# A change to a kernel

A Trainium2 kernel in raw Bass. Each change is traced through the code before it is run; then its result is given, and at the end why.

## The inputs

From the reference program:

~~~python
D_MODEL = 1024
BATCH = 1
SEQ = 512
DEPTH = 1
CTX_LEN = 256
GRID_W = 64
ATTN_HEADS = 8
ATTN_KV_HEADS = 2
ATTN_GROUP = ATTN_HEADS // ATTN_KV_HEADS
HEAD_DIM = 128
ROPE_AXIS_DIM = HEAD_DIM // 2
ROPE_THETA = 10000.0
Q_BLOCK = 128
GDN_HEADS = 8
GDN_DK = 128
GDN_DV = 128
GDN_CHUNK = 64
SHORT_CONV = 3
D_FF = 2816
FFN_CONV = 3
NORM_EPS = 1e-6
ATTN_Q_W = ATTN_HEADS * HEAD_DIM
ATTN_KV_W = ATTN_KV_HEADS * HEAD_DIM
GDN_QK_W = GDN_HEADS * GDN_DK
GDN_V_W = GDN_HEADS * GDN_DV
GDN_CONV_W = 2 * GDN_QK_W + GDN_V_W
IN_SPLITS = (ATTN_KV_W, ATTN_KV_W, GDN_CONV_W, 2 * GDN_HEADS, 2 * GDN_HEADS, ATTN_Q_W, GDN_V_W, 2 * D_MODEL)
CTX_COLS = 2 * ATTN_KV_W + GDN_CONV_W + 4 * GDN_HEADS
IN_COLS = CTX_COLS + ATTN_Q_W + GDN_V_W + 2 * D_MODEL
DEPTH_2 = 2
CHUNK = 64
D_MIX = D_MODEL
POOL_WIDTH = D_MIX // 4
DIFF_WIDTH = D_MIX // 2
GLA_WIDTH = D_MIX // 4
POOL_WINDOWS = (2, 4, 8, 16)
POOL_GROUPS = len(POOL_WINDOWS)
POOL_GDIM = POOL_WIDTH // POOL_GROUPS
EPS = 1e-6
def setup_inputs(seed=0):
    out = dict(first_inputs(seed))
    for name, value in second_inputs(seed + 1).items():
        if name != "x":
            out[name + "_2"] = value
    return out
def setup_inputs(seed=0):
    import zlib
    import numpy as np
    out = dict(_drawn_inputs(seed))
    spreads = {}
    factors = {'q_norm_w': 8.0,
     'k_norm_w': 8.0,
     'gdn_norm_w': 5.855,
     'ffn_conv_b': 4.752,
     'diff_lq2_2': 5.708,
     'gla_b_gate_2': 3.51,
     'gla_norm_g_2': 3.23}
    for name, (base, spread) in spreads.items():
        noise = np.random.default_rng([zlib.crc32(name.encode()), seed]).standard_normal(out[name].shape)
        drawn = base * np.exp(spread * noise) if base else spread * noise
        out[name] = jnp.asarray(drawn.astype(out[name].dtype))
    for name, factor in factors.items():
        out[name] = (out[name] * factor).astype(out[name].dtype)
    return out
~~~

## The kernel

This version passes the check below. Parts that the changes do not touch are left out, as marked.

~~~python
from contextlib import ExitStack, nullcontext
import concourse.bass as bass
import numpy as np
from concourse import mybir
F32 = mybir.dt.float32
F32R = mybir.dt.float32r
ALU = mybir.AluOpType
ACT = mybir.ActivationFunctionType
AX_X = mybir.AxisListType.X
P = 128
D = 1024
KD = D // P
# ... lines 13 to 39 left out
    at = 0
# ... lines 41 to 49 left out
def _table_columns():
    at = 0
    for name, n in (("eps", 1), ("sel", 3), ("ones", P), ("ident", P), ("le", P), ("ge", P), ("lt", P), ("gt", P),
# ... lines 53 to 61 left out
def shape_tables():
# ... lines 63 to 68 left out
    put("le", (r <= c) * 1.0)
    put("ge", (r >= c) * 1.0)
# ... lines 71 to 107 left out
    def one(self):
        self.total += 1
        return self.sem, 1
# ... lines 111 to 113 left out
    def at(self, n):
        return self.sem, self.base + n
def build(nc, t_vecs, t_mats, t_tabs, t_rope, t_x, t_w, out):
    with ExitStack() as top:
# ... lines 118 to 151 left out
        def tab(name, i=0, n=P):
            return tabs[:, TAB[name] + i:TAB[name] + i + n]
        ident, ones = tab("ident"), tab("ones")
# ... lines 155 to 178 left out
        at = {"issued": 0, "used": 0, "hi": 0, "lo": 0}
        def stream_weights(sp, n_stage, ahead=RING, beyond=0):
            at["stage_end"] = unit_used.base + max(n_stage, 1) - (0 if ahead else 1) + beyond
            last = min(at["used"] + n_stage + ahead, len(units))
# ... lines 183 to 244 left out
        def mod_columns(g, rows, bank, turned):
            for c in range(2):
                j = 2 * g + c
                mm = nc.tensor.matmul(ps[:, bank, 2 * j:2 * j + 2], rows[:, c * P:(c + 1) * P], tab("sel", 0, 2),
                                      start=True, stop=True)
            mm.then_inc(*turned.one())
        def mod_bias(dve, a, b, bank, mod_b):
            nc.vector.tensor_tensor(mod[:, a:b, :], ps[:, bank, 2 * a:2 * b].rearrange("p (j v) -> p j v", v=2),
                                    vec("b_mod", a, b - a).unsqueeze(2).to_broadcast([P, b - a, 2]),
                                    ALU.add).then_inc(*mod_b.one())
            dve.wait_ge(*mod_b.at(1))
            c = KD if a == 0 else 4 * KD
            nc.vector.tensor_scalar(mod[:, c:c + KD, :], mod[:, c:c + KD, :], 1.0, None,
                                    ALU.add).then_inc(*mod_b.one())
        norm_in = [sig(f"norm_in{k}") for k in range(KD)]
        def stage_modulation(x, scratch, sq_scratch):
# ... lines 261 to 265 left out
            landed, tabs_in, silu_c, mod_b = sig("vecs_landed"), sig("tabs_landed"), sig("silu_c"), sig("mod_b")
            tabs_rest, cleared = sig("tabs_rest"), sig("silu_c_zero")
            rows_ok, turned = sig("mod_rows"), sig("mod_turned")
# ... lines 269 to 272 left out
            with stage_block() as block:
# ... lines 274 to 289 left out
                def _(act):
# ... lines 291 to 302 left out
                    nc.scalar.activation(root, acc[:, 0:TOK], ACT.Sqrt, scale=1.0 / D,
                                         bias=tab("eps", 0, 1)).then_inc(*root_ok.one())
                @block.tensor
                def _(pe):
                    pe.wait_ge(*silu_c.at(1))
                    for g in range(n_groups):
                        if g >= len(banks):
                            pe.wait_ge(*rows_ok.at(g - len(banks) + 1))
# ... lines 311 to 320 left out
                    for g in range(n_groups):
                        pe.wait_ge(*rows_ok.at(g + 1))
                        mod_columns(g, rows[:, g], 0, turned)
                @block.vector
                def _(dve):
                    def row_copy(g):
                        dve.wait_ge(*unit_used.at(2 * g + 2))
                        nc.vector.tensor_copy(rows[:, g], ps[:, banks[g % len(banks)], 0:2 * P]).then_inc(*rows_ok.one())
# ... lines 329 to 342 left out
                    mod_bias(dve, 0, MOD_FIRST, 0, mod_b)
            stage_end()
        def norm_steps(ctx, src, dst, n_tok, scale_of, shift_of=None, summed=False):
# ... lines 346 to 354 left out
            def norm_act(act):
# ... lines 356 to 361 left out
                nc.scalar.activation(root[:], acc[:, 0:n_tok], ACT.Sqrt, scale=1.0 / D,
                                     bias=tab("eps", 0, 1)).then_inc(*root_ok.one())
# ... lines 364 to 440 left out
        def stage_attn_inputs(h, xn, q, kk, vtok, spare):
# ... lines 442 to 450 left out
            with ExitStack() as s:
# ... lines 452 to 456 left out
                with stage_block() as block:
# ... lines 458 to 462 left out
                    def _(pe):
# ... lines 464 to 473 left out
                        for n in range(n_items + 2):
# ... lines 475 to 488 left out
                            if n >= 2:
# ... lines 490 to 493 left out
                                nc.tensor.matmul(ps[:, 6 + i % 2, :], tab("rot"), items[i][0][:, 0:LAT],
                                                 start=True, stop=True).then_inc(*rot_ok.one())
                    @block.scalar
                    def _(act):
# ... lines 498 to 503 left out
                        for n in range(n_items + 1):
# ... lines 505 to 519 left out
                            if n > 0:
# ... lines 521 to 525 left out
                                nc.scalar.activation(root[:, i % 2, 0:m], pair(2)[:, 0:m], ACT.Sqrt,
                                                     scale=1.0 / HD, bias=tab("eps", 0, 1)).then_inc(*root_ok.one())
# ... lines 528 to 577 left out
        def stage_attention(q, kk, vtok, pt, spill):
            s_ok, max_ok, nmax_ok, exp_ok, rinv_ok = (sig("score_done"), sig("max_done"), sig("nmax_done"),
# ... lines 580 to 585 left out
            with ExitStack() as s:
# ... lines 587 to 593 left out
                with stage_block() as block:
# ... lines 595 to 603 left out
                    def _(pe):
                        def scores(i):
                            h, t = divmod(i, TL)
                            if i > 1:
                                pe.wait_ge(*exp_ok.at(i - 1))
# ... lines 609 to 635 left out
                    def _(dve):
# ... lines 637 to 644 left out
                        for i in range(n_items):
                            dve.wait_ge(*exp_ok.at(i + 1))
# ... lines 647 to 654 left out
                    def _(act):
                        def exponentials(i):
# ... lines 657 to 659 left out
                            nc.scalar.activation(pr[:, i % 2, :], pair(i % 2)[:, 0:TOK], ACT.Exp, scale=scale,
                                                 bias=nmx[:, i:i + 1],
                                                 accum_out=rsum[:, i:i + 1]).then_inc(*exp_ok.one())
# ... lines 663 to 679 left out
        def stage_gdn_inputs(h, q, kk, v, beta, log_a, spare, spill):
# ... lines 681 to 696 left out
            with ExitStack() as s:
# ... lines 698 to 703 left out
                with stage_block() as block:
                    @block.sync
                    def _(sp):
                        stream_weights(sp, n_items + 1, ahead=0)
# ... lines 708 to 751 left out
                    def _(act):
# ... lines 753 to 762 left out
                        nc.scalar.activation(gt[:, 2, :], gt[:, 1, :], ACT.Exp, scale=-1.0).then_inc(*ga_ok.one())
                        nc.scalar.activation(gt[:, 5, 0:16], vec("a_log", 0, 16), ACT.Exp).then_inc(*ga_ok.one())
# ... lines 765 to 774 left out
                        for n in range(n_items):
# ... lines 776 to 786 left out
                            if 0 <= i < n_unit:
# ... lines 788 to 790 left out
                                nc.scalar.activation(root[:, i % 2, 0:width(i)], pair(3)[:, 0:width(i)], ACT.Sqrt,
                                                     bias=tab("eps", 0, 1)).then_inc(*root_ok.one())
# ... lines 793 to 843 left out
                                nc.vector.reciprocal(r, r).then_inc(*rs_ok.one())
                                dve.wait_ge(*rs_ok.at(i + 1))
                                nc.vector.scalar_tensor_tensor(out=x, in0=x, scalar=HD ** -0.5 if i < GH else 1.0,
                                                               in1=r, op0=ALU.mult,
                                                               op1=ALU.mult).then_inc(*scaled.one())
            stage_end()
        def stage_gdn(q, kk, v, beta, log_a, o_tok):
            def S1(name):
                return sig("gdn_" + name)
            sums_ok, exp_ok, be_ok, zero_ok = S1("sums"), S1("exps"), S1("beta_eg"), S1("zero")
            pD, pKK, pQK, pKT, pVT, pPT = (S1("pe_decay"), S1("pe_kk"), S1("pe_qk"), S1("pe_ktok"),
                                           S1("pe_vtok"), S1("pe_attnT"))
            pY, pU, pY4, pU4, pY5, pU5 = (S1("pe_y"), S1("pe_u"), S1("pe_y32"), S1("pe_u32"),
                                               S1("pe_y64"), S1("pe_u64"))
            pKS, pO1, pDL, pS, pO2 = S1("pe_ks"), S1("pe_qs"), S1("pe_delta"), S1("pe_state"), S1("pe_attn_v")
            aPk = S1("act_pack")
            aE, aKS, aDL, aKD, aI, aUd, aT4 = (S1("act_decay"), S1("act_ks"), S1("act_delta"), S1("act_kdec"),
                                               S1("act_ident"), S1("act_u32"), S1("act_t32"))
            dN, dP, dPT, dBV = S1("dve_n"), S1("dve_attn"), S1("dve_attnT"), S1("dve_bv")
            dY1, dU1, dT1, dY, dU, dT = (S1("dve_y1"), S1("dve_u1"), S1("dve_t1"), S1("dve_y"), S1("dve_u"),
                                         S1("dve_t"))
            dY4, dU4, dY5, dU5 = S1("dve_y32"), S1("dve_u32"), S1("dve_y64"), S1("dve_u64")
            dR, dS, dO1, dO2 = S1("dve_rhs"), S1("dve_state"), S1("dve_o1"), S1("dve_o2")
            lAu, lE, lSt, lO = S1("pool_au"), S1("pool_be"), S1("pool_state"), S1("pool_o")
            rest_in, rest_used = norm_in[0:4], S1("rest_used")
# ... lines 869 to 880 stand in the diff
                return 2 * n + d + 1
            def l_of(n, lev, d):
                return (2 * n + d) * LEVELS + lev + 1
            PIECES = 16
            LAG = PIECES // 2
            def pieces():
                for s in range((STEPS + 1) * PIECES + LAG):
                    for d in range(2):
                        n, k = divmod(s - LAG * d, PIECES)
                        if 0 <= n <= STEPS:
                            yield n, k, d
            def blocks(d):
                return ((3, 2), (1, 0)) if d else ((0, 1), (2, 3))
            def halves(d):
                return (H64, 0) if d else (0, H64)
            with ExitStack() as s:
                buf = {n: sb(s, "gdn_" + n, G, QUAD * P) for n in ("E", "U", "kd", "bv", "X", "St", "Pt", "O")}
                up, tp = sb(s, "gdn_u32", 2, GH * B32), sb(s, "gdn_t32", 2, GH * B32)
                ysb, t64 = sb(s, "gdn_y", 2, GH * H64), sb(s, "gdn_t64", 2, GH * H64)
                fac = sb(s, "gdn_fac", 3, 2 * TT * GH)
                be = sb(s, "gdn_be", 2, TT, GH)
                rest_rows = sb(s, "mod_rows_buf", 2, 2 * P)
                la = log_a[:].rearrange("p d t h -> p d (t h)")
                nn_all = ring[:, 0:2, :].rearrange("p d (h s) -> p d h s", s=P)
                u_all = buf["U"][:].rearrange("p (d two) (h s) -> p d (two h) s", d=2, s=P)
                def nn(g):
                    return ring[:, g // 2, (g % 2) * QUAD * P:(g % 2 + 1) * QUAD * P]
                def au(g):
                    return ring[:, 2 + g // 2, (g % 2) * QUAD * P:(g % 2 + 1) * QUAD * P]
                def by_head(a, n=QUAD):
                    return a.rearrange("p (h s) -> p h s", h=n)
                def B(name, g):
                    return buf[name][:, g, :]
# ... lines 914 to 919 left out
                def aux(g):
                    return ps[:, g, :]
# ... lines 922 to 925 left out
                def own(g):
                    return ps[:, 4 + g, :]
                def rest_bank(j):
                    return own(2 + j % 2)
# ... lines 930 to 947 left out
                with stage_block() as block:
                    @block.sync
                    def _(sp):
                        for i in range(2 * N_REST):
# ... lines 952 to 954 left out
                        sp.wait_ge(*pD.at(n_of(STEPS - 1, G - 1)))
                        sp.wait_ge(*pY5.at(d_of(STEPS - 1, 1)))
                        stream_weights(sp, 0)
                    @block.gpsimd
                    def _(pool):
                        def decay_operand(n, g):
                            nc.gpsimd.tensor_tensor(by_head(au(g)), rows(tab("gt" if g < 2 else "lt")),
                                                    col(log_a, n, g), ALU.mult).then_inc(*lAu.one())
                        def beta_decay(n, g):
                            pool.wait_ge(*aE.at(n_of(n, g)))
                            if n > 0:
                                pool.wait_ge(*pY5.at(d_of(n - 1, g // 2)))
                            nc.gpsimd.tensor_tensor(by_head(nn(g)), Bh("E", g), col(beta, n, g),
                                                    ALU.mult).then_inc(*lE.one())
                        def scale_state(t, g):
                            if t >= CS:
                                pool.wait_ge(*pO1.at(n_of(t - CS, g)))
                            else:
                                pool.wait_ge(*pKS.at(n_of(t, g)))
                            if t > 0:
                                pool.wait_ge(*dS.at(n_of(t - 1, g)))
                            nc.gpsimd.tensor_tensor(Bh("St", g), Bh("St", g), col(facs(2), t, g),
                                                    ALU.mult).then_inc(*lSt.one())
                        def add_out(t, g):
                            tile, h0 = order[g // 2][t], QUAD * (g % 2)
                            dst = o_tok[:, tile, h0 * P:(h0 + QUAD) * P]
                            pool.wait_ge(*dO2.at(n_of(t - CS, g)))
                            if t > CS or g:
                                pool.wait_ge(*lO.at(n_of(t - CS, g) - 1))
                            nc.gpsimd.tensor_tensor(dst, dst, B("O", g), ALU.add).then_inc(*lO.one())
                        for g in range(G):
# ... lines 986 to 994 stand in the diff
                                nc.gpsimd.memset(buf["St"][:], 0.0).then_inc(*zero_ok.one())
                                pool.wait_ge(*zero_ok.at(3))
                                pool.wait_ge(*exp_ok.at(1))
                            elif k == 1 and n == 1 and d == 0:
                                pool.wait_ge(*rest_used.at(2 * N_REST))
                                nc.gpsimd.memset(o_tok[:], 0.0).then_inc(*zero_ok.one())
                                pool.wait_ge(*zero_ok.at(4))
                            elif k in (4, 5) and 0 <= t < STEPS - 1:
                                scale_state(t, (a, b)[k - 4])
                            elif k == 6 and n + 1 < STEPS:
                                for g in (a, b):
                                    pool.wait_ge(*pD.at(n_of(n, g)))
                                    decay_operand(n + 1, g)
                            elif k in (11, 12) and t >= CS:
                                add_out(t, (a, b)[k - 11])
                    @block.scalar
                    def _(act):
                        act.wait_ge(*sums_ok.at(1))
                        nc.scalar.activation(fac[:].rearrange("p a b -> p (a b)"), ps[:, 7, 0:6 * TT * GH],
                                             ACT.Exp).then_inc(*exp_ok.one())
                        act.wait_ge(*be_ok.at(1))
                        def decay_factor(n, g):
                            act.wait_ge(*pD.at(n_of(n, g)))
                            if n > CS:
# ... lines 1019 to 1025 stand in the diff
                                mm = nc.scalar.activation(Bh("X", g)[:, h, :], by_head(own(g))[:, h, :],
                                                          ACT.Copy, scale=one_col(be, t, g, h))
                            mm.then_inc(*aKS.one())
                        def k_decayed(n, g):
                            act.wait_ge(*pKT.at(n_of(n, g)))
                            if n > 0:
                                act.wait_ge(*pS.at(n_of(n - 1, g)))
                            for h in range(QUAD):
                                mm = nc.scalar.activation(Bh("kd", g)[:, h, :], by_head(own(g))[:, h, :],
                                                          ACT.Copy, scale=one_col(facs(1), n, g, h))
                            mm.then_inc(*aKD.one())
                        for n, k, d in pieces():
# ... lines 1038 to 1045 stand in the diff
                                               .to_broadcast([P, GH, B32])).then_inc(*aI.one())
                            elif k == 1 and t >= 0:
                                scaled_ks(t, a)
                            elif k == 2:
                                if prepare:
                                    act.wait_ge(*dN.at(n_of(n, b)))
                                    if n > 0:
                                        act.wait_ge(*pY4.at(d_of(n - 1, d)))
                                    for i in range(4):
                                        r = block_rows(i)
                                        mm = nc.scalar.copy(by_head(up[r, d, :], GH),
                                                            nn_all[r, d, :, B32 * i:B32 * (i + 1)])
                                    mm.then_inc(*aPk.one())
                                if t >= 0:
                                    scaled_ks(t, b)
                            elif k in (5, 6) and t >= 0:
                                g = (a, b)[k - 5]
# ... lines 1063 to 1068 stand in the diff
                                if n > 0:
                                    act.wait_ge(*pDL.at(n_of(n - 1, b)))
                                for i in range(4):
                                    r = block_rows(i)
                                    mm = nc.scalar.copy(u_all[r, d, :, B32 * i:B32 * (i + 1)],
                                                        by_head(up[r, d, :], GH))
                                mm.then_inc(*aUd.one())
                                act.wait_ge(*dT.at(l_of(n, LEVELS - 1, d)))
                                if n > 0:
                                    act.wait_ge(*pU5.at(d_of(n - 1, d)))
                                for i in blocks(d)[0]:
                                    r, c = block_rows(i), B32 * (i % 2)
                                    mm = nc.scalar.copy(by_head(t64[r, d, :], GH)[:, :, c:c + B32],
                                                        by_head(tp[r, d, :], GH))
                                mm.then_inc(*aT4.one())
                            elif k == 14 and n < STEPS - 1:
                                k_decayed(n, a)
                                k_decayed(n, b)
                        split_hi(act, 0)
                    @block.vector
                    def _(dve):
                        def transposed(d, done):
                            nc.vector.transpose(tp[:, d, :], up[:, d, :]).then_inc(*done.one())
                        def right_side(t, g):
                            dve.wait_ge(*aKS.at(n_of(t, g)))
                            dve.wait_ge(*dBV.at(n_of(t, g)))
                            nc.vector.tensor_tensor(B("bv", g), B("bv", g), B("X", g), ALU.add).then_inc(*dR.one())
                        def out_of_state(t, g):
# ... lines 1097 to 1099 left out
                            nc.vector.tensor_tensor(Bh("O", g), by_head(own(g)), col(facs(0), t, g),
                                                    ALU.mult).then_inc(*dO1.one())
                        def new_state(t, g):
                            dve.wait_ge(*pS.at(n_of(t, g)))
                            dve.wait_ge(*lSt.at(n_of(t, g)))
                            nc.vector.tensor_tensor(B("St", g), B("St", g), own(g), ALU.add).then_inc(*dS.one())
                        def out_of_chunk(t, g):
                            dve.wait_ge(*pO2.at(n_of(t - CS, g)))
                            dve.wait_ge(*dO1.at(n_of(t - CS, g)))
                            nc.vector.tensor_tensor(B("O", g), B("O", g), own(g), ALU.add).then_inc(*dO2.one())
                        def decayed_scores(n, g):
                            dve.wait_ge(*pQK.at(n_of(n - CS, g)))
                            nc.vector.tensor_tensor(B("E", g), B("E", g), own(g), ALU.mult).then_inc(*dP.one())
                        def masked_scores(n, g):
# ... lines 1114 to 1116 left out
                            nc.vector.tensor_tensor(Bh("Pt", g), by_head(own(g)), rows(tab("le" if g < 2 else "ge")),
                                                    ALU.mult).then_inc(*dPT.one())
                        def v_scaled(n, g):
# ... lines 1120 to 1122 left out
                            nc.vector.tensor_tensor(Bh("bv", g), by_head(own(g)), col(beta, n, g),
                                                    ALU.mult).then_inc(*dBV.one())
                        def y_masked(d, name, lev):
                            m = tab(name, lev * B32 // 2, B32 // 2).unsqueeze(1)
# ... lines 1127 to 1129 left out
                        dve.wait_ge(*exp_ok.at(1))
                        nc.vector.scalar_tensor_tensor(out=be[:], in0=beta[:], scalar=-1.0, in1=facs(0),
                                                       op0=ALU.mult, op1=ALU.mult).then_inc(*be_ok.one())
                        def gram_decayed(n, g):
                            dve.wait_ge(*lE.at(n_of(n, g)))
                            dve.wait_ge(*pKK.at(n_of(n, g)))
                            nc.vector.tensor_tensor(nn(g), nn(g), aux(g), ALU.mult).then_inc(*dN.one())
                        def one_off(n, d):
                            m = tab("one_up" if d else "one_lo", 0, B32 // 2).unsqueeze(1)
                            left = joined(tp[:, d, :], 1 - d, 1)
                            dve.wait_ge(*aPk.at(d_of(n, d)))
# ... lines 1141 to 1144 left out
                            dve.wait_ge(*dY1.at(d_of(n, d)))
                            dve.wait_ge(*aI.at(d_of(n, d)))
                            nc.vector.tensor_tensor(left, left, packed(ysb[:, d, 0:GH * B32 // 2], 1),
                                                    ALU.add).then_inc(*dT1.one())
                            dve.wait_ge(*dT1.at(d_of(n, d)))
# ... lines 1150 to 1160 left out
                        def rest_copy(j):
# ... lines 1162 to 1164 left out
                            nc.vector.tensor_copy(rest_rows[:, j % 2], rest_bank(j)[:, 0:2 * P]).then_inc(*rows_ok.one())
                        def rest_bias(j):
                            m = MOD_FIRST + 2 * (j - 1)
                            dve.wait_ge(*turned.at(j))
                            nc.vector.tensor_tensor(
                                mod[:, m:m + 2, :],
                                rest_bank(j)[:, 2 * P:2 * P + 4].rearrange("p (j v) -> p j v", v=2),
                                vec("b_mod", m, 2).unsqueeze(2).to_broadcast([P, 2, 2]), ALU.add).then_inc(*mod_b.one())
                        for n, k, d in pieces():
                            t, a, b = n - 1, 2 * d, 2 * d + 1
                            prepare = n < STEPS
                            if k == 0 and t >= CS:
                                masked_scores(t, a)
                            elif k == 1:
                                if prepare:
# ... lines 1180 to 1182 left out
                            elif k == 2:
                                if prepare:
# ... lines 1185 to 1187 left out
                            elif k == 3:
                                if prepare:
# ... lines 1190 to 1194 left out
                            elif k in (4, 6, 8, 10):
                                if prepare:
# ... lines 1197 to 1199 left out
                                elif k == 8 and 0 <= t < STEPS - 1:
# ... lines 1201 to 1203 left out
                            elif k in (5, 7, 9, 11):
                                if prepare:
                                    level_u(n, (k - 5) // 2, d)
                                if k == 9 and 0 <= t < STEPS - 1:
# ... lines 1208 to 1210 left out
                            elif k == 12 and prepare:
                                if n >= CS:
                                    decayed_scores(n, a)
                                dve.wait_ge(*pY4.at(d_of(n, d)))
                                nc.vector.tensor_scalar(ysb[:, d, 0:GH * B32], y_bank(d)[:, 0:GH * B32], -1.0, None,
                                                        ALU.mult).then_inc(*dY4.one())
                            elif k == 13 and prepare:
# ... lines 1218 to 1223 left out
                                dve.wait_ge(*pU4.at(d_of(n, d)))
# ... lines 1225 to 1236 left out
                            elif k == 14 and prepare:
                                dst = half_rows(halves(d)[0])
                                dve.wait_ge(*pY5.at(d_of(n, d)))
                                nc.vector.tensor_scalar(ysb[dst, d, :], y_bank(d)[dst], -1.0, None,
                                                        ALU.mult).then_inc(*dY5.one())
                            elif k == 15 and prepare:
                                dst, src = halves(d)
                                dve.wait_ge(*pU5.at(d_of(n, d)))
                                nc.vector.tensor_copy(u_all[half_rows(dst), d, :, src:src + H64],
                                                      by_head(u_bank(d)[half_rows(dst)], GH)).then_inc(*dU5.one())
                            if (n, k, d) in rest_at:
                                j = rest_at.index((n, k, d))
# ... lines 1249 to 1251 left out
                            elif (n, k, d) == REST_END:
                                rest_bias(N_REST)
                                dve.wait_ge(*mod_b.at(N_REST))
                                nc.vector.tensor_scalar(mod[:, 4 * KD:5 * KD, :], mod[:, 4 * KD:5 * KD, :], 1.0, None,
                                                        ALU.add).then_inc(*mod_b.one())
                        split_lo(dve, 0)
                    @block.tensor
                    def _(pe):
                        for d in range(2):
                            for i, m in enumerate((tab("le" if d == 0 else "ge"), tab("gt" if d == 0 else "lt"),
# ... lines 1262 to 1279 left out
                        def y_level(n, lev, d):
                            if lev == 0:
                                pe.wait_ge(*dU1.at(d_of(n, d)))
# ... lines 1283 to 1292 left out
                        def u_level(n, lev, d):
                            pe.wait_ge(*dY.at(l_of(n, lev, d)))
                            if lev == 0:
                                pe.wait_ge(*dT1.at(d_of(n, d)))
# ... lines 1297 to 1314 left out
                        def u_32(n, d):
                            pe.wait_ge(*dY4.at(d_of(n, d)))
# ... lines 1317 to 1329 left out
                        def y_64(n, d):
                            pe.wait_ge(*aUd.at(d_of(n, d)))
                            pe.wait_ge(*dU4.at(d_of(n, d)))
# ... lines 1333 to 1339 left out
                        def u_64(n, d):
                            pe.wait_ge(*dY5.at(d_of(n, d)))
                            pe.wait_ge(*aT4.at(d_of(n, d)))
# ... lines 1343 to 1345 left out
                                mm = nc.tensor.matmul(u_bank(d)[r, c], t64[r, d, c], ysb[r, d, c],
                                                      start=True, stop=True)
                            mm.then_inc(*pU5.one())
                        def query_state(t, g):
                            pe.wait_ge(*aKS.at(n_of(t, g)))
                            four(own(g), lambda h: chunk(q, t, g, h), part("St", g), pO1)
                        def delta(t, g):
                            pe.wait_ge(*dR.at(n_of(t, g)))
                            pe.wait_ge(*dU5.at(d_of(t, g // 2)))
                            if t >= CS:
                                pe.wait_ge(*dO1.at(n_of(t - CS, g)))
                            four(own(g), part("U", g), part("bv", g), pDL)
                        def state(t, g):
                            pe.wait_ge(*aDL.at(n_of(t, g)))
                            four(own(g), part("kd", g), part("X", g), pS)
                        def scores_v(t, g):
                            pe.wait_ge(*aDL.at(n_of(t, g)))
                            if t < STEPS - 1:
                                pe.wait_ge(*dS.at(n_of(t, g)))
                            four(own(g), part("Pt", g), part("X", g), pO2)
                        def query_key(n, g):
                            if n > CS:
                                pe.wait_ge(*dO2.at(n_of(n - 1 - CS, g)))
                            else:
                                pe.wait_ge(*dS.at(n_of(n - 1, g)))
# ... lines 1371 to 1382 stand in the diff
                                pe.wait_ge(*zero_ok.at(3))
                            else:
                                pe.wait_ge(*dS.at(n_of(t - 1, g)))
                            if t >= CS:
                                pe.wait_ge(*dPT.at(n_of(t - CS, g)))
                            else:
                                pe.wait_ge(*aKD.at(n_of(t, g)))
                            four(own(g), lambda h: chunk(kk, t, g, h), part("St", g), pKS)
                        def rest_columns(j):
                            pe.wait_ge(*rows_ok.at(j))
                            if j == 1:
                                pe.wait_ge(*exp_ok.at(1))
                            if j > 2:
                                pe.wait_ge(*mod_b.at(j - 2))
                            for c in range(2):
                                mm = nc.tensor.matmul(rest_bank(j)[:, 2 * P + 2 * c:2 * P + 2 * c + 2],
                                                      rest_rows[:, (j - 1) % 2, c * P:(c + 1) * P], tab("sel", 0, 2),
                                                      start=True, stop=True)
                            mm.then_inc(*turned.one())
                        def rest_of_mod(j):
                            if j > 0:
                                rest_columns(j)
                            for i in (2 * j, 2 * j + 1):
                                pe.wait_ge(*rest_in[i % 4].at(16 * (i // 4 + 1)))
                                for k in range(4):
                                    mm = nc.tensor.matmul(rest_bank(j)[32 * k:32 * k + 32, 0:2 * P],
                                                          cs[:, 4 * (i % 2) + k, :],
                                                          o_tok[:, i % 4, k * 2 * P:(k + 1) * 2 * P],
# ... lines 1411 to 1425 stand in the diff
                            four_t(own(g), lambda h: chunk(kk, n, g, h), pKT)
                        def scores_turned(n, g):
                            pe.wait_ge(*(aKD if n < STEPS - 1 else dBV).at(n_of(n, g)))
                            pe.wait_ge(*dP.at(n_of(n - CS, g)))
                            four_t(own(g), part("E", g), pPT)
                        for n, k, d in pieces():
                            t, a, b = n - 1, 2 * d, 2 * d + 1
                            prepare = n < STEPS
                            if (n, k, d) in rest_at:
                                rest_of_mod(rest_at.index((n, k, d)))
# ... lines 1436 to 1444 stand in the diff
                                g = (a, b)[k - 1]
                                if prepare:
                                    gram(n, g)
                                if t >= 0:
                                    key_state(t, g)
                            elif k == 3 and t >= CS:
                                query_state(t, a)
                            elif k in (4, 6, 8, 10):
                                if prepare:
                                    y_level(n, (k - 4) // 2, d)
                                if k == 4 and t >= CS:
                                    query_state(t, b)
                                elif k == 6 and t >= 0:
                                    delta(t, b)
                                elif k == 8 and 0 <= t < STEPS - 1:
                                    state(t, b)
                                elif k == 10 and t >= CS:
                                    scores_v(t, b)
                            elif k in (5, 7, 9, 11):
                                if prepare:
                                    u_level(n, (k - 5) // 2, d)
                                if k == 5 and t >= 0:
                                    delta(t, a)
                                elif k == 7 and 0 <= t < STEPS - 1:
                                    state(t, a)
                                elif k == 9 and t >= CS:
                                    scores_v(t, a)
# ... lines 1472 to 1477 stand in the diff
                            elif k == 13 and prepare:
                                u_32(n, d)
                                v_turned(n, a)
                                v_turned(n, b)
                            elif k == 14 and prepare:
                                y_64(n, d)
                                if n < STEPS - 1:
                                    k_turned(n, a)
                                    k_turned(n, b)
                            elif k == 15 and prepare:
                                u_64(n, d)
                                if n >= CS:
                                    scores_turned(n, a)
            stage_end()
        def stage_gdn_out(h, o_tok, gdn, attn, y, mats, spill_h, spill_attn):
            z_ok, sq_ok, ss_ok, root_ok = sig("z_silu"), sig("o_sq"), sig("o_ss"), sig("o_root")
            rs_ok, on_ok, tr_ok, done = sig("o_rstd"), sig("o_normed"), sig("o_tr"), sig("gdn_done")
            high, low, mats_in = sig("gdn_hi"), sig("gdn_lo"), sig("mats_landed")
            h_hi, h_lo, a_hi, a_lo = sig("h_hi"), sig("h_lo"), sig("attn_hi"), sig("attn_lo")
            ov = o_tok[:].rearrange("p t (h e) -> p (t h) e", e=P)
            with ExitStack() as s:
                sq = sb(s, "o_sq_buf", TL * GH // 2, P)
                ss = sb(s, "o_ss_buf", TL * GH)
                zs = sb(s, "z_buf", 2, LAT)
                go = sb(s, "gdn_f32", 2, LAT)
                with stage_block() as block:
# ... lines 1504 to 1538 left out
                    def _(act):
# ... lines 1540 to 1544 left out
                        nc.scalar.activation(ss[:], ss[:], ACT.Sqrt, scale=1.0 / HD,
                                             bias=tab("eps", 0, 1)).then_inc(*root_ok.one())
# ... lines 1547 to 1886 left out
        def root_of_sum(act, bank, dst, root_ok):
            act.wait_ge(*sig("norm_sum").at(0))
            nc.scalar.activation(dst, ps[:, bank, :], ACT.Sqrt, scale=1.0 / D,
                                 bias=tab("eps", 0, 1)).then_inc(*root_ok.one())
        def stage_mixer(layer, u, x, first_gain, rstd, mats, mix):
# ... lines 1892 to 1906 left out
            s_ok, max_ok, nmax_ok, exp_ok, rinv_ok = (sig("score_done"), sig("max_done"), sig("nmax_done"),
# ... lines 1908 to 1933 left out
            with ExitStack() as s:
# ... lines 1935 to 1967 left out
                with stage_block() as block:
# ... lines 1969 to 1972 left out
                    def _(pool):
# ... lines 1974 to 1977 left out
                        for tile in range(2):
# ... lines 1979 to 1986 left out
                            nc.gpsimd.tensor_tensor(pw[:, tile, :], pw[:, tile, :],
                                                    tab("inv_count", tile * LAT, LAT),
# ... lines 1989 to 1993 left out
                    def _(pe):
# ... lines 1995 to 2033 left out
                        def scores(i):
# ... lines 2035 to 2037 left out
                            if i > 1:
                                pe.wait_ge(*exp_ok.at(2 * (i - 1)))
# ... lines 2040 to 2044 left out
                            def masked(m):
                                return nc.tensor.matmul(score(i, m)[:, n - 64:n], tab("mask_q")[0:32, :],
                                                        tab("mask_k")[0:32, 64:128], start=False, stop=True)
# ... lines 2048 to 2171 left out
                    def _(act):
                        split_hi(act, 1)
                        root_of_sum(act, 4, rstd[:] if first_gain is None else first, root_ok)
                        if first_gain is not None:
                            act.wait_ge(*mid_ok.at(2))
                            nc.scalar.activation(rstd[:], second, ACT.Sqrt, scale=1.0 / D,
                                                 bias=tab("eps", 0, 1)).then_inc(*root_ok.one())
# ... lines 2179 to 2181 left out
                        nc.scalar.activation(lam[:, 2:4], ps[:, 7, 0:2], ACT.Exp).then_inc(*lame_ok.one())
# ... lines 2183 to 2190 left out
                        nc.scalar.activation(xg[:, 1, :], xg[:, 1, :], ACT.Exp, scale=-1.0).then_inc(*a_ok.one())
# ... lines 2192 to 2202 left out
                        nc.scalar.activation(ex[:], bc[:], ACT.Exp, scale=1.0 / 16).then_inc(*a_ok.one())
                        nc.scalar.activation(xg[:, 1, :], bc[:], ACT.Exp, scale=-1.0 / 16).then_inc(*a_ok.one())
                        act.wait_ge(*d_ok.at(6))
                        nc.scalar.activation(xg[:, 2, :], xg[:, 2, :], ACT.Exp, scale=1.0 / 16).then_inc(*a_ok.one())
# ... lines 2207 to 2228 left out
                        def exponentials(i):
# ... lines 2230 to 2235 left out
                            for m in range(2):
                                nc.scalar.activation(pr[:, i % 2, m, 0:n], score(i, m), ACT.Exp, scale=scale,
                                                     bias=nmx[:, i, m:m + 1],
                                                     accum_out=rsum[:, i, m:m + 1]).then_inc(*exp_ok.one())
# ... lines 2240 to 2255 left out
                        for s in range(SLOTS):
# ... lines 2257 to 2260 left out
                            if s == 0:
                                act.wait_ge(*d_ok.at(22))
                                nc.scalar.activation(gss[:], gss[:], ACT.Sqrt, scale=1.0 / 64,
                                                     bias=tab("eps", 0, 1)).then_inc(*a_ok.one())
# ... lines 2265 to 2292 left out
                            if s % 2 == 0 and s > 0:
                                h = (s - 2) // 2
                                act.wait_ge(*sq_ok.at(TL * (h + 1)))
                                nc.scalar.activation(oss[:, TL * h:TL * h + TL], oss[:, TL * h:TL * h + TL], ACT.Sqrt,
                                                     bias=tab("eps", 0, 1)).then_inc(*hroot_ok.one())
                    @block.vector
                    def _(dve):
# ... lines 2300 to 2361 left out
                        nc.vector.tensor_tensor_scan(bc[:], tab("keep", 0, LAT), xg[:, 0, :], 0.0, ALU.mult,
# ... lines 2363 to 2378 left out
                        for h in range(4):
                            dve.wait_ge(*p_ok.at(3 + h))
                            nc.vector.tensor_tensor(at_[:, :, h, :],
                                                    ps[:, SCORE_BANKS[h], :].rearrange("p (t c) -> p t c", t=TL),
                                                    tab("causal64").unsqueeze(1).to_broadcast([P, TL, P]),
# ... lines 2384 to 2408 left out
                        def probabilities(i):
                            n = (i % TL + 1) * P
                            dve.wait_ge(*exp_ok.at(2 * i + 2))
# ... lines 2412 to 2523 left out
        def stage_final(y, store):
# ... lines 2525 to 2528 left out
            with ExitStack() as s:
                r = sb(s, "final_rstd", TL)
                row = sb(s, "final_row", LAT)
                with stage_block() as block:
# ... lines 2533 to 2543 left out
                    def _(act):
                        act.wait_ge(*sum_ok.at(0))
                        nc.scalar.activation(r[:], ps[:, 4, 0:TL], ACT.Sqrt, scale=1.0 / D,
                                             bias=tab("eps", 0, 1)).then_inc(*root_ok.one())
# ... lines 2548 to 2660 left out
    def put(name, a, at=0):
# ... lines 2662 to 2745 left out
~~~

## The check

Each version is built for the chip and then run in the instruction-level simulator with its race detector on. The run must end, and the outputs must be finite and agree with the reference within bounds. A version can fail by a data race, a semaphore race, a deadlock, NaN or inf, wrong values, a read of memory that it has not written, or a refusal by the build. The simulator fills memory that was never written with NaN and refuses most reads of bytes that still belong to an earlier tile.

## Change 1, to the kernel above

~~~diff
--- before.py
+++ after.py
@@ -869,12 +869,14 @@
             rows_ok, turned, mod_b = sig("mod_rows"), sig("mod_turned"), sig("mod_b")
             rest = t_w["mod_rest"]
             N_REST = len(rest) // 2
-            rest_at = [(0, k, 0) for k in (0, 1, 2, 3, 4, 5, 7, 8, 10, 11)] + [(0, k, 1) for k in (4, 5, 7, 8, 10, 11)]
-            REST_END = (0, 12, 1)
+            rest_at = [(0, k, 0) for k in (1, 2, 3, 4, 6, 7, 9, 10, 11)] + [(0, k, 1) for k in (4, 5, 6, 7, 8, 9, 10)]
+            REST_END = (0, 11, 1)
             G, STEPS, CS = 4, TT, CTX // P
             B32, H64 = 32, 64
             order = [[TL + i for i in range(CS)] + list(range(TL)),
                      [TL + CS - 1 - i for i in range(CS)] + list(range(TL - 1, -1, -1))]
+            def ahead(n):
+                return 0 < n <= CS
             def n_of(t, g):
                 return G * t + g + 1
             def d_of(n, d):
@@ -986,9 +988,12 @@
                             decay_operand(0, g)
                         for n, k, d in pieces():
                             t, a, b = n - 1, 2 * d, 2 * d + 1
-                            if k == 0 and n < STEPS:
+                            if k == 0 and n < STEPS and not ahead(n):
                                 beta_decay(n, a)
                                 beta_decay(n, b)
+                            elif k == 15 and ahead(n + 1):
+                                beta_decay(n + 1, a)
+                                beta_decay(n + 1, b)
                             elif k == 1 and n == d == 0:
                                 nc.gpsimd.memset(t64[:], 0.0).then_inc(*zero_ok.one())
                                 nc.gpsimd.memset(buf["U"][:], 0.0).then_inc(*zero_ok.one())
@@ -1019,7 +1024,7 @@
                                 act.wait_ge(*pPT.at(n_of(n - 1 - CS, g)))
                             elif n > 0:
                                 act.wait_ge(*lE.at(n_of(n - 1, g)))
-                            nc.scalar.activation(B("E", g), aux(g), ACT.Exp).then_inc(*aE.one())
+                            nc.scalar.activation(B("E", g), own(g) if ahead(n) else aux(g), ACT.Exp).then_inc(*aE.one())
                         def scaled_ks(t, g):
                             act.wait_ge(*pKS.at(n_of(t, g)))
                             for h in range(QUAD):
@@ -1038,8 +1043,12 @@
                             t, a, b = n - 1, 2 * d, 2 * d + 1
                             prepare = n < STEPS
                             if k == 0 and prepare:
-                                decay_factor(n, a)
-                                decay_factor(n, b)
+                                if n > CS:
+                                    decay_factor(n, a)
+                                    decay_factor(n, b)
+                                elif n == d == 0:
+                                    for g in range(G):
+                                        decay_factor(0, g)
                                 if n > 0:
                                     act.wait_ge(*pU4.at(d_of(n - 1, d)))
                                 nc.scalar.copy(by_head(tp[:, d, :], GH), tab("ident32", 0, B32).unsqueeze(1)
@@ -1063,6 +1072,9 @@
                                 act.wait_ge(*pDL.at(n_of(t, g)))
                                 nc.scalar.copy(B("X", g), own(g)).then_inc(*aDL.one())
                             elif k == 12 and prepare:
+                                if ahead(n + 1):
+                                    decay_factor(n + 1, a)
+                                    decay_factor(n + 1, b)
                                 if n == 0:
                                     act.wait_ge(*zero_ok.at(2))
                                 act.wait_ge(*dU.at(l_of(n, LEVELS - 1, d)))
@@ -1371,12 +1383,20 @@
                             four(own(g), lambda h: chunk(q, n, g, h), lambda h: chunk(kk, n, g, h), pQK)
                         def decay(n, g):
                             pe.wait_ge(*lAu.at(n_of(n, g)))
-                            if n > 0:
+                            if n > CS:
                                 pe.wait_ge(*dU5.at(d_of(n - 1, g // 2)))
-                            nc.tensor.matmul(aux(g), tab("le" if g < 2 else "ge"), au(g),
+                            elif n > 1:
+                                pe.wait_ge(*dS.at(n_of(n - 2, g)))
+                            elif n == 1 and g > 1:
+                                pe.wait_ge(*rows_ok.at(N_REST))
+                                pe.wait_ge(*mod_b.at(N_REST))
+                            nc.tensor.matmul(own(g) if ahead(n) else aux(g), tab("le" if g < 2 else "ge"), au(g),
                                              start=True, stop=True).then_inc(*pD.one())
                         def gram(n, g):
-                            pe.wait_ge(*aE.at(n_of(n, g)))
+                            if ahead(n):
+                                pe.wait_ge(*dU5.at(d_of(n - 1, g // 2)))
+                            else:
+                                pe.wait_ge(*aE.at(n_of(n, g)))
                             four(aux(g), lambda h: chunk(kk, n, g, h), lambda h: chunk(kk, n, g, h), pKK)
                         def key_state(t, g):
                             if t == 0:
@@ -1411,15 +1431,10 @@
                                                           start=i % 2 == 0, stop=i % 2 == 1)
                                 mm.then_inc(*rest_used.one())
                         def v_turned(n, g):
-                            if n == 0 and g > 1:
-                                pe.wait_ge(*rows_ok.at(N_REST))
-                                pe.wait_ge(*mod_b.at(N_REST))
                             if n >= CS:
                                 pe.wait_ge(*dP.at(n_of(n - CS, g)))
-                            elif n > 0:
-                                pe.wait_ge(*dS.at(n_of(n - 1, g)))
                             else:
-                                pe.wait_ge(*exp_ok.at(1))
+                                pe.wait_ge(*aE.at(n_of(n + 1, g)))
                             four_t(own(g), lambda h: chunk(v, n, g, h), pVT)
                         def k_turned(n, g):
                             pe.wait_ge(*dBV.at(n_of(n, g)))
@@ -1436,9 +1451,12 @@
                             elif (n, k, d) == REST_END:
                                 rest_columns(N_REST)
                             if k == 0:
-                                if prepare:
+                                if prepare and n > CS:
                                     decay(n, a)
                                     decay(n, b)
+                                elif n == d == 0:
+                                    for g in range(G):
+                                        decay(0, g)
                                 if t >= CS:
                                     scores_turned(t, b)
                             elif k in (1, 2):
@@ -1472,6 +1490,9 @@
                                 elif k == 11 and CS <= n < STEPS:
                                     query_key(n, a)
                             elif k == 12 and prepare:
+                                if ahead(n + 1):
+                                    decay(n + 1, a)
+                                    decay(n + 1, b)
                                 y_32(n, d)
                                 if n >= CS:
                                     query_key(n, b)
~~~

### Trace

1. Hunks in order.
- 869: `rest_at` and `REST_END` move; `ahead(n)` is added. With CTX=256, CS=2, TT=STEPS=6, so ahead is true for n=1,2.
- 986 (pool): `beta_decay` for n=1,2 moves to piece k=15 of n-1 (nn, `lE`).
- 1019 (act): `decay_factor` reads `own(g)` (bank 4+g) instead of `aux(g)` (bank g) for n=1,2.
- 1038, 1063 (act): all four factors of n=0 come at (0,0,0); n=1,2 come at k=12 of n-1 (`aE`, E).
- 1371 (pe): `decay` gets a new target and new waits; `gram` waits `dU5` when ahead.
- 1411: `v_turned` loses the rest, `dS` and `exp_ok` waits and waits `aE` of n+1.
- 1436, 1472 (pe): issue places of `decay` (`pD`).

2. Counter order. `n_of(t,g)=4t+g+1`. Piece (n,k,d) is at s=16n+k+8d. `pD`: n=0 gives 1..4 at s=0; n=1 gives 5,6 at s=12 and 7,8 at s=20; n=2 gives 9,10 at s=28 and 11,12 at s=36; n=3 returns to k=0, s=48 and 56, giving 13..16. `aE` follows the same sequence. `lE`: 1,2 at s=0; 3,4 at s=8; 5,6 at s=15; 7,8 at s=23; 9,10 at s=31; 11,12 at s=39; then s=48. Each value still names its own item. At (1,0) and (2,0) pool falls through its elif chain without a second call. At k=15 nothing else on pool is displaced.

3. Operand `au`. Pool writes `decay_operand(0,g)` for all four before the loop, so four decays at s=0 find `lAu` 1..4. For n=1 it is written at (0,6,d) after `pD.at(n_of(0,g))`; the decay reads it at (0,12,d). The next overwrite at (1,6,d) waits `pD.at(n_of(1,g))`. Closed.

4. Is bank 4+g free for decay(1,g)? For g=0,1, t is -1 throughout n=0, so key_state, delta and state are absent, and v_turned(0) comes one piece later. The sums sit in bank 7 only (288 columns). For g=2,3 the banks carry the modulation rest. The moved waits `rows_ok.at(N_REST)` and `mod_b.at(N_REST)` now precede decay(1,2) and, by queue position, everything after. They cover both the last copy and the last bias read of banks 6 and 7. The first write to bank 7, in `rest_columns(1)`, still waits `exp_ok.at(1)`.

5. Bank 4+g for decay(2,g) at (1,12,d). Its users at t=0 are key_state, read by act (`aKS`); delta, read by act (`aDL`), which `state` waits for; and state, read by the vector engine in `new_state` (`dS`). The wait is `elif n > 1: pe.wait_ge(*dS.at(n_of(n - 2, g)))`, that is dS(0,g), the last reader. `scores_v` and `query_state` need t>=2. `query_key` needs n>=2, while ahead decays are issued only at n=0,1, so they never meet at k=11 or 12. Closed.

6. Does `v_turned` overwrite factors before act has read them? It waits `aE.at(n_of(n + 1, g))` for n=0,1: values 5..8 and 9..12. That increment sits on the activation reading `own(g)`. The removed dS wait is implied, since decay(2,g) waited for it before producing what act read. For n=2..5, `dP` is unchanged. The target is one full bank of 512 fp32, legal for the matmul, and act may read PSUM.

7. Does the smaller set of waits expose `aux`? decay(n) used to wait dU5(n-1) before filling aux. Now `gram` waits `dU5.at(d_of(n - 1, g // 2))` itself for n=1,2. The dU5 increment is the last vector read of that direction's U bank, and `u_64` on the PE queue already waited `dY5` for the Y bank. The lines placing y_bank and u_bank are left out. v_turned writes own(g) at k=13 with y_64 and u_64 still to come, and nothing in the new waits changes their owner. At n=3, decay waits dU5(2), act reads aux, and gram waits aE(3). At n=0, act's reads of aux are covered by gram's wait on aE(0,g).

8. Is E or nn overwritten too early? decay_factor(1,g) and (2,g) wait `lE.at(n_of(n - 1, g))`: lE(0,g) comes at s=0/8 and lE(1,g) at s=15/23. No other reader of E exists before n=2, because `decayed_scores` needs n>=CS. For nn, aE used to imply dU5(n-1). Now beta_decay(1,0) at s=15 can precede u_64(0). `u_64` reads t64 and ysb, not nn. The last nn reader is y_64, and `pool.wait_ge(*pY5.at(d_of(n - 1, g // 2)))` remains. act's pack read of nn precedes that through aPk. Closed.

9. Rest schedule. The old list has 10+6=16 entries, the new one 9+7=16, matching the passing count. Positions are s=1,2,3,4,6,7,9,10,11 for d=0 and s=12..18 for d=1. All indices rise. REST_END is s=19, one piece before decay(1,2) at s=20. With the old REST_END (s=20, start of the same piece) rest_bias(16) would run only at the end of the vector piece (0,12,1). Does that piece still hold anything back? rest_bias(16) now ends vector piece (0,11,1) and needs only turned(16), issued at the start of PE piece (0,11,1). No cycle.

10. Consecutive rest slots s=9..18: could PE at the start of a piece wait for a vector piece that waits on PE later? `rest_columns(j)` waits rows_ok(j), produced at the end of the previous rest piece in the vector stream. The printed vector bodies wait for PE items of the same or an earlier piece: Y4 at 12, U4 at 13, Y5 at 14, U5 at 15. Within d=1, PE has issued body s-1 before it waits at s. At the d=0 to d=1 crossing, j=8 is at s=11 and j=9 at s=12, also ordered.

11. Other cycles. Act at (0,12,0) waits pD(1,0), issued first in PE's same piece, which needs lAu from pool s=6. PE at (0,13,0) then waits aE(1,0), ahead of the rest of act's piece. Pool at s=17 waits rest_used 32, produced by PE at s=18. PE up to there needs at most lE(1,0), lE(1,1), now issued at s=15, and zero_ok(3) from s=1. At s=23 beta_decay(1,2) needs aE(1,2) from s=20 and pY5 from s=22; what those need from pool is queued before. At s=28, decay(2,0) waits dS(0,0), which needs lSt from s=20. At s=36, dS(0,2) needs lSt from s=28. Act at (1,12,d) waits lE(1,g), long issued. No cycle appears.

12. Bank collision. The Trainium skill's PSUM page warns that two engines on one bank and quadrant at once raise an error. Act reads bank 4+g between pD and aE, and PE returns to it only in v_turned behind aE. The vector engine's v_scaled read comes behind v_turned's result; its waits are left out but its PSUM data is still v_turned's. The rest reads of banks 6 and 7 end before decay(1,2..3).

13. Weighing. No fault was found. The riskiest new access is decay(n+1,g) writing own(g) at k=12. It is closed by dS(n-2) for n=2, the rows_ok/mod_b waits for g>1, and v_turned's aE wait afterwards. What remains open is only in omitted lines, such as the vector rest slots and the bank helpers. A pass is forecast.

Verdict before the run: it passes the check (chance of passing: 88 in 100).

### Result

The version failed with a data race.

~~~text
RaceCondition: Single-core race (core 0)
WRITE(gdn_t32) without proper synchronization with prior op READ(gdn_t32) which is Activation instruction #313, but this WRITE is only synchronized with Activation instructions through #312.
Prior Instruction I-4353 : ACT TensorCopy wait:S[gdn_dve_t]>=4 out=[dt.float32@gdn_t64_set:[[1024, 32], [64, 8], [1, 32]]] in=[dt.float32@gdn_t32_set:[[512, 32], [1, 256]]] 
Current Instruction I-4366 : ACT TensorCopy wait:S[gdn_pe_u32]>=1 out=[dt.float32@gdn_t32_set:[[512, 128], [1, 256]]] in=[dt.float32@tabs_set+804:[[3140, 128], [0, 8], [1, 32]]]  update:S[gdn_act_ident]++1
~~~

## Trying a fix

The message concerns two copies by the scalar engine on `gdn_t32`. The read, #313, is the first copy into `t64` at piece (0,12,0): it waits `dT` at 4, which is `l_of(0, 3, 0)`. The write, I-4366, puts `ident32` into `tp[:, 0]` at (1,0,0) and waits only `pU4` at 1. `u_32` at k=13 does not wait for `aT4`. The ordering up to #312 likely comes from `pKT` in `k_decayed`, since `k_turned` follows `y_64`, which waits `aUd`. Before the change, `decay_factor(1, g)` stood ahead of the write, and its `pD` followed `dU5`, `pU5` and `aT4`. Moving it to k=12 and keeping k=0 only for `n > CS` removed that chain for n=1,2 in both directions. The write has to wait for the read; `aT4` of n-1 marks exactly its end, whereas `pU5` would also wait for a matmul that never reads `tp`.

~~~diff
--- before.py
+++ after.py
@@ -1052,4 +1052,5 @@
                                 if n > 0:
                                     act.wait_ge(*pU4.at(d_of(n - 1, d)))
+                                    act.wait_ge(*aT4.at(d_of(n - 1, d)))
                                 nc.scalar.copy(by_head(tp[:, d, :], GH), tab("ident32", 0, B32).unsqueeze(1)
                                                .to_broadcast([P, GH, B32])).then_inc(*aI.one())
~~~

`aT4` counts 1, 2, 3 at s=12, 20, 28, and the waits at s=16, 24, 32 ask for 1, 2, 3. Each increment is already queued ahead on the same engine, so no deadlock arises, and later ones follow the wait. The other reuse by this engine, packing `up` at k=2, is covered by `dN`, `pKK` and gram's `dU5`. The remaining risk is a lost ordering in left-out vector lines. Chance of passing: 87 in 100.

The patched version passed the check.

The run confirms that waiting for `aT4` of n-1 orders the reuse of `tp`, and nothing further was reported; the patched version was not run on a chip. The patch cures the fault and keeps every moved call. For n of 3 and more, the wait repeats an order that `pD` already gives. `pU5` of n-1 at the same place would also do. The source of #312 and the content of `u_32` partly rest on left-out lines.

## Why change 1 failed

The deciding rule is the checker's, from the message: a reuse on the scalar engine needs a semaphore path or an explicit drain behind the engine's earlier access. Until the change, `decay_factor(n, g)` ahead of the identity copy brought that path from the previous n, though its own buffers are others.

On a chip, not run, harm is unlikely. The Trainium skill's TensorE page calls ACT strict FIFO, and the eight `k_decayed` activations stand between, though no page guarantees that the earlier read has completed.

The trace in hindsight. Steps 7 and 8 hold for the buffers they name, but they stopped too early. Step 8 wrote "aE used to imply dU5(n-1)" but followed that loss only for E and nn, and step 7 only for `aux` and its neighbours. Both assumed that the moved waits protected just the buffers their own instructions touch.

No step visited the line left behind in the k=0 branch, `nc.scalar.copy(by_head(tp[:, d, :], GH), ...)`. Listing the waits before it would have shown `pU4` alone for n=1 and 2, and then the question of what covers each reader of `tp`, the engine's own included.

Step 11's search for cycles stands, but it tested deadlock only, so it could not see a lost ordering. Step 13 was false in finding no fault, in claiming that only omitted lines stayed open, and in its forecast of a pass. The patched version passed with one added wait on a printed line.

To carry over. When waiting instructions move out of a branch, list what each remaining instruction there on the same engine inherited through them, following the chain back to the earlier accesses, that engine's own included, of each buffer it reads or overwrites.
